# Two-layer conditioned transformer with latent attention, convolution mixer and expert-choice experts

A Trainium2 kernel in raw Bass, and a series of changes to it. Each change is traced through the code, then its result is given.

The kernel runs two layers on one core: a latent-attention mixer and a convolution mixer, each followed by a router and 16 experts that each pick 64 of 512 tokens. Five engine programs run side by side and are ordered by counting semaphores, many of them one per layer. In `mixer_out` the tensor engine forms the output projection of four 128-token tiles in alternating pairs of `PS` banks, transposes the normalized rows into banks 4 and 5 and writes router logits into bank 6. The scalar engine computes squares and roots and copies one half of `hfT`; the vector engine adds the residual, normalizes and writes the other half. The sync engine streams expert weights in four DMAs of 16 increments each, and the gpsimd engine gathers token rows and scatters expert outputs.

## The inputs

The reference program's inputs, by name, type and shape:

~~~text
x: float32 [1, 512, 1024]
c: float32 [1, 1024]
ctx: float32 [1, 256, 1024]
c_ctx: float32 [1024]
norm_mix: float32 [2, 1024]
norm_ffn: float32 [2, 1024]
ada_w: float32 [2, 1024, 6144]
ada_b: float32 [2, 6144]
mla_w_in: float32 [1, 1024, 704]
mla_q_norm: float32 [1, 384]
mla_w_qb: float32 [1, 384, 1536]
mla_kv_norm: float32 [1, 256]
mla_w_kvb: float32 [1, 256, 2048]
mla_q_gain: float32 [1, 192]
mla_k_gain: float32 [1, 192]
mla_w_out: float32 [1, 1024, 1024]
conv_w_in: float32 [1, 1024, 3072]
conv_w: float32 [1, 3, 1024]
conv_w_out: float32 [1, 1024, 1024]
router_w: float32 [2, 1024, 16]
exp_w_gate: float32 [2, 16, 1024, 1024]
exp_w_up: float32 [2, 16, 1024, 1024]
exp_w_down: float32 [2, 16, 1024, 1024]
~~~

## The kernel

This version passes the check below. Parts that the changes do not touch are left out, as marked.

~~~python
from contextlib import ExitStack
import numpy as np
import concourse.bass as bass
from concourse import mybir
F32 = mybir.dt.float32
U32 = mybir.dt.uint32
ALU = mybir.AluOpType
ACT = mybir.ActivationFunctionType
AX = mybir.AxisListType
P = 128
BANK = 512
GRID_W = 64
ROPE_THETA = 10000.0
EPS = 1e-6
EC_CAPACITY = 2
class Chain:
    def __init__(self, eng, sem):
        self.eng, self.sem, self.n = eng, sem, 0
    def link(self, ins):
        self.n = self.n + 1
        ins.then_inc(self.sem, 1)
        self.eng.wait_ge(self.sem, self.n)
def wait(eng, sem, n):
    if not (isinstance(n, int) and n <= 0):
        eng.wait_ge(sem, n)
def first_then_loop(eng, body, n, last=0):
    body(0)
    with eng.Fori(1, n - last) as i:
        body(i)
    for i in range(n - last, n):
        body(i)
def build(nc, x, c, ctx, c_ctx, norm_mix, norm_ffn, ada_w, ada_b, mla_w_in, mla_q_norm, mla_w_qb,
          mla_kv_norm, mla_w_kvb, mla_q_gain, mla_k_gain, mla_w_out, conv_w_in, conv_w, conv_w_out,
          router_w, exp_w_gate, exp_w_up, exp_w_down, ident_in, rope_in, out):
    _, T, D = x.shape
    CX = ctx.shape[1]
    KEYS = CX + T
    KC = D // P
    XT, CT = T // P, CX // P
    NT = XT + CT
    QL, KVL = mla_q_norm.shape[1], mla_kv_norm.shape[1]
    QC, KVC = QL // P, KVL // P
    QK = mla_q_gain.shape[1]
    NOPE = P
    ROPE = QK - NOPE
    RF = ROPE // 4
    HEADS = mla_w_qb.shape[2] // QK
    PAIRS = HEADS // 2
    LAT = mla_w_in.shape[2]
    VD = mla_w_kvb.shape[2] // HEADS - NOPE
    E, FF = exp_w_gate.shape[1], exp_w_gate.shape[3]
    CAP = EC_CAPACITY * T // E
    SCALE = float(QK) ** -0.5
    HALF = D // 2
    SCR = KEYS // 2
    UNITS = 6 * D // BANK
    FIRST_UNITS = 4
    assert VD == P and D == FF == 2 * BANK and T == BANK and CAP * 2 == P and D == KC * P and LAT == QL + KVL + ROPE
    es = ExitStack()
    with es:
        def sb(name, cols, dt=F32, rows=P):
            return es.enter_context(nc.sbuf_tensor(name, [rows, cols], dt))[:, :]
        def sem(name):
            return es.enter_context(nc.semaphore(name))
        R = [sb(f"ring{n}", KC * FF) for n in range(3)]
        W = sb("work", 22528)
        PS = es.enter_context(nc.psum_tensor("ps", [P, 8, BANK], F32))
# ... lines 68 to 78 left out
        NR = 127
        V_NM, V_NF, V_ADA, V_QN, V_KVN, V_GQ, V_GK, V_CONV = 0, 16, 32, 96, 99, 101, 102, 103
# ... lines 81 to 108 left out
        xn_dram = nc.dram_tensor("xn_rows", (T, D), F32, kind="Internal").ap()
        mid_dram = nc.dram_tensor("mid_rows", (T, D), F32, kind="Internal").ap()
        parts_dram = [nc.dram_tensor(f"ada_parts{L}", (UNITS, P, BANK), F32, kind="Internal").ap() for L in range(2)]
# ... lines 112 to 193 left out
        def layer_sems(*names):
            return [[sem(f"{n}{L}") for L in range(2)] for n in names]
        (mo_done, x_new, x_std, xn_ready, xnT, hf_a, hf_d, lg_done, lg_neg, lg_exp, lg_aff, affT_ps) = layer_sems(
            "mo_done", "x_new", "x_std", "xn_ready", "xnT", "hf_a", "hf_d", "lg_done", "lg_neg", "lg_exp", "lg_aff",
            "affT_ps")
        acc_stored, xn_st0, xn_st1, slots_f, slots_T, slots_ready = layer_sems(
            "acc_stored", "xn_st0_", "xn_st1_", "slots_f", "slots_T", "slots_ready")
        (wg_in, wu_in, wd_in, row_copied, row_out_ok, xs_in0, xs_in1, xs_T, xs_mod, gate_mm, up_mm, silu_ok, hid_ok, hid_T, hidT_ok,
         down_mm, y_ok, scattered) = layer_sems(
            "wg_in", "wu_in", "wd_in", "row_copied", "row_out_ok", "xs_in0_", "xs_in1_", "xs_T", "xs_mod", "gate_mm", "up_mm",
            "silu_ok", "hid_ok", "hid_T", "hidT_ok", "down_mm", "y_ok", "scattered")
        TILES = [CT + t for t in range(XT)] + list(range(CT))
        PARTS = 4
        U0, U1 = (UNITS - FIRST_UNITS) // PAIRS, UNITS // PAIRS
        UP = U0 + U1
        T_BANKS = [0, 1, 3, 4, 5]
        ADA_BANKS = [2, 6]
        LAT_BANKS = [4, 2]
        PAIR_BANKS = [0, 2, 7, 7, 7]
        K_PARTS = [(0, 8), (8, 2 * NT)]
        PROJ_BANKS = [6, 7, 1, 3]
        BEHIND = {1: 2, 4: 3, 7: 4}
        assert UP == len(PAIR_BANKS)
        def unit_of(i, q):
            return (0, FIRST_UNITS + U0 * i + q) if q < U0 else (1, U1 * i + q - U0)
        LATER = [(0, n) for n in range(FIRST_UNITS, UNITS)] + [(1, n) for n in range(UNITS)]
        def later_units(L):
            return range(FIRST_UNITS, UNITS) if L == 0 else range(UNITS, 2 * UNITS)
        def collect_bank(g):
            return 7 if g < FIRST_UNITS else 6 + g % 2
        block = es.enter_context(nc.Block())
        @block.sync
        def _(sp):
# ... lines 227 to 234 left out
            for L in range(2):
                sp.dma_start(gate_mix[L], ada_b[L:L + 1, 2 * D:3 * D].to_broadcast([P, D])).then_inc(misc_in, 16)
                for h in range(2):
                    sp.dma_start(gate_ffn[L][64 * h:64 * h + 64, :],
                                  ada_b[L:L + 1, 5 * D + HALF * h:5 * D + HALF * (h + 1)].to_broadcast([64, HALF])
                                  ).then_inc(misc_in, 16)
                sp.dma_start(router[L], router_w[L].rearrange("(k p) e -> p k e", p=P)).then_inc(misc_in, 16)
            for h in range(2):
                sp.dma_start(rope_gain[:, h, :], (mla_q_gain, mla_k_gain)[h][:, NOPE:QK].to_broadcast([P, ROPE])).then_inc(misc_in, 16)
# ... lines 244 to 250 left out
            def store_unit(i, q):
                L, n = unit_of(i, q)
                sp.wait_ge(unit_copied, UP * i + q + 1)
                sp.dma_start(parts_dram[L][n], ada_part[:, q % 2, :]).then_inc(unit_stored[q % 2], 16)
# ... lines 255 to 267 left out
            store_unit(PAIRS - 1, UP - 1)
            sp.wait_ge(unit_mm, UP * PAIRS)
            sp.dma_start(mla_out[1], mla_w_out[0, :, BANK:D].rearrange("(k p) n -> p k n", p=P)).then_inc(out_half_in, 16)
            sp.wait_ge(unit_stored[0], 16 * 3 * PAIRS)
            sp.wait_ge(unit_stored[1], 16 * 2 * PAIRS)
            def load_parts(L, n0):
                sp.dma_start(parts_sb[L], parts_dram[L][n0:UNITS].rearrange("n p c -> p n c")).then_inc(parts_in, 16)
            sp.wait_ge(proj, 10 * PAIRS)
            load_parts(0, FIRST_UNITS)
            def load_expert(w, dst, L, e, done):
                for k in range(0, KC, KC // PARTS):
                    sp.dma_start(dst[:, k:k + KC // PARTS, :],
                                 w[L, e][k * P:(k + KC // PARTS) * P, :].rearrange("(k p) n -> p k n", p=P)).then_inc(done, 16)
            def stores(L):
                for t in range(XT):
                    if L == 0 and t == XT // 2:
                        sp.wait_ge(ada_sum, 2 * UNITS)
                        load_expert(exp_w_gate, wg1, 0, 1, wg1_in)
                    if L == 1 and t == XT - 1:
                        sp.wait_ge(mo_done[1], XT)
                        load_expert(exp_w_gate, wg1, 1, 1, wg1_in)
                    sp.wait_ge(x_new[L], t + 1)
                    sp.dma_start(acc_dram[L][t * P:(t + 1) * P, :], xres[L][:, t, :]).then_inc(acc_stored[L], 16)
                    sp.wait_ge(xn_ready[L], t + 1)
                    sp.dma_start(xn_dram[t * P:(t + 1) * P, :], xnt[:, t % 2, :]).then_inc((xn_st0, xn_st1)[t % 2][L], 16)
            def expert_stream(L):
                sp.wait_ge(xs_in0[L], 16)
                load_expert(exp_w_up, wu1, L, 1, wu1_in)
                sp.wait_ge(gate_mm[L], 1)
                load_expert(exp_w_gate, wg, L, 2, wg_in[L])
                sp.wait_ge(up_mm[L], 1)
                load_expert(exp_w_up, wu, L, 2, wu_in[L])
                for e in (1, 2):
                    sp.wait_ge(down_mm[L], e)
                    load_expert(exp_w_down, wd, L, e, wd_in[L])
                with sp.Fori(3, E) as e:
                    sp.wait_ge(gate_mm[L], e)
                    load_expert(exp_w_gate, wg, L, e, wg_in[L])
                    sp.wait_ge(up_mm[L], e)
                    load_expert(exp_w_up, wu, L, e, wu_in[L])
                    sp.wait_ge(down_mm[L], e)
                    load_expert(exp_w_down, wd, L, e, wd_in[L])
            sp.wait_ge(pv_done, HEADS)
            sp.wait_ge(oT_ready, HEADS)
            sp.dma_start(xres[0], x[0].rearrange("(t p) d -> p t d", p=P)).then_inc(xres_in, 16)
            load_expert(exp_w_gate, wg, 0, 0, wg_in[0])
            sp.wait_ge(ada_sum, UNITS)
            load_parts(1, 0)
            stores(0)
            sp.wait_ge(mo_done[0], XT)
            load_expert(exp_w_up, wu, 0, 0, wu_in[0])
            load_expert(exp_w_down, wd, 0, 0, wd_in[0])
            expert_stream(0)
            def load_conv(w, dst, m, h, done):
                sp.dma_start(dst[:, :, h * HALF:(h + 1) * HALF],
                             w[0, :, m * D + h * HALF:m * D + (h + 1) * HALF].rearrange("(k p) n -> p k n", p=P)
                             ).then_inc(done, 16)
            for h in range(2):
                load_conv(conv_w_in, w_cb, 0, h, cb_in)
            sp.wait_ge(up_mm[0], E)
            sp.wait_ge(scattered[0], 16 * E)
            sp.dma_start(xres[1], mid_dram.rearrange("(t p) d -> p t d", p=P)).then_inc(xres_in, 16)
            for h in range(2):
                load_conv(conv_w_in, w_cc, 1, h, cc_in[h])
                load_conv(conv_w_in, w_cv, 2, h, cv_in[h])
            sp.dma_start(w_conv_out, conv_w_out[0].rearrange("(k p) n -> p k n", p=P)).then_inc(mixw_in[1], 16)
            sp.wait_ge(conv_mm, KC)
            load_expert(exp_w_up, wu, 1, 0, wu_in[1])
            load_expert(exp_w_down, wd, 1, 0, wd_in[1])
            stores(1)
            sp.wait_ge(acc_stored[1], 16 * XT)
            load_expert(exp_w_gate, wg, 1, 0, wg_in[1])
            expert_stream(1)
            sp.wait_ge(scattered[1], 16 * E)
        @block.tensor
        def _(pe):
            mm, tr = nc.tensor.matmul, nc.tensor.transpose
            def ada_product(u):
                b = ADA_BANKS[u % 2]
                pe.wait_ge(ada_in[u], 16)
                if u >= 2:
# ... lines 349 to 354 left out
            def ada_collect(g):
                L, n = (0, g) if g < FIRST_UNITS else LATER[g - FIRST_UNITS]
                kind, half, b = n // 2, n % 2, collect_bank(g)
                if g < FIRST_UNITS:
                    pe.wait_ge(ada_rows, g + 1)
                    part = ada_part[:, g % 2, :]
                    if g >= 1:
                        pe.wait_ge(ada_out, g)
                else:
                    pe.wait_ge(parts_in, 16 * (L + 1))
                    part = parts_sb[L][:, n - (0 if L else FIRST_UNITS), :]
                    pe.wait_ge(ada_out, g - 1)
                if kind == 2:
                    last = mm(PS[:, b, :], selx, part, start=True, stop=True)
                elif kind == 5:
                    last = mm(PS[64 * half:64 * half + 64, b, :], selx[:, 0:64], part, start=True, stop=True)
                else:
                    for q in range(4):
                        last = mm(PS[:, b, 2 * q:2 * q + 2], part[:, q * P:(q + 1) * P], sel2, start=True, stop=True)
                last.then_inc(ada_sum, 1)
            pe.wait_ge(cond_in, 48)
            pe.wait_ge(silu_c, 1)
            tr(PS[:, 7, 0:2 * KC], cond_rows[0:2 * KC, :], ident[0:2 * KC, 0:2 * KC]).then_inc(setup_T, 1)
            def input_T(g):
                b = T_BANKS[g % 5]
# ... lines 380 to 391 left out
            pe.wait_ge(vec_in, 16 * 12)
            tr(PS[:, 7, P:P + NR], vec_rows[0:NR, :], ident[0:NR, 0:NR]).then_inc(setup_T, 1)
            pe.wait_ge(consts, 4)
            pe.wait_ge(setup_out, 2)
# ... lines 396 to 434 left out
            pe.wait_ge(ada_rows, FIRST_UNITS)
            pe.wait_ge(ada_out, FIRST_UNITS)
            def pair(i):
                def unit(q):
# ... lines 439 to 529 left out
                probs_T(2 * XT - 1)
                values(1)
            first_then_loop(pe, pair, PAIRS)
            def mixer_out(L):
                pe.wait_ge(mixw_in[L], 16)
                if L == 0:
                    pe.wait_ge(oT_ready, HEADS)
                else:
                    pe.wait_ge(z_ready, KC)
                def product(t, h):
                    if L == 0 and t == 0 and h == 1:
                        pe.wait_ge(out_half_in, 16)
                    for k in range(KC):
                        last = mm(PS[:, 2 * (t % 2) + h, :], mixT[L][:, k, t * P:(t + 1) * P],
                                  w_out[L][h][:, k, :], start=k == 0, stop=k == KC - 1)
                    if h == 1:
                        last.then_inc(mo_done[L], 1)
                def rows_T(v):
                    pe.wait_ge(xn_ready[L], v + 1)
                    pe.wait_ge(hf_a[L], v)
                    pe.wait_ge(hf_d[L], v)
                    for k in range(KC):
                        last = tr(PS[:, 4 + k // 4, (k % 4) * P:(k % 4 + 1) * P], xnt[:, v % 2, k * P:(k + 1) * P], ident)
                    last.then_inc(xnT[L], 1)
                def logits(v):
                    if L == 0 and v == 0:
                        pe.wait_ge(ada_out, 2 * UNITS)
                    pe.wait_ge(hf_a[L], v + 1)
                    for k in range(KC):
                        if k == KC // 2:
                            pe.wait_ge(hf_d[L], v + 1)
                        last = mm(PS[:, 6, v * E:(v + 1) * E], hfT[:, v % 2, k * P:(k + 1) * P], router[L][:, k, :],
                                  start=k == 0, stop=k == KC - 1)
                    last.then_inc(lg_done[L], 1)
                for t in range(XT):
                    if t >= 2:
                        pe.wait_ge(x_std[L], t - 1)
                    product(t, 0)
                    if t >= 1:
                        rows_T(t - 1)
                    product(t, 1)
                    if L == 0 and t < 2:
                        for g in later_units(t):
                            ada_collect(g)
                    if t >= 1:
                        logits(t - 1)
                rows_T(XT - 1)
                logits(XT - 1)
                pe.wait_ge(lg_aff[L], 1)
                for t in range(XT):
                    last = tr(PS[0:E, 7, t * P:(t + 1) * P], aff[:, t, :], ident)
                last.then_inc(affT_ps[L], 1)
                pe.wait_ge(slots_f[L], 1)
                tr(PS[:, 7, 0:E], slots_i, ident[0:E, 0:E])
                tr(PS[:, 7, E:2 * E], slots_v, ident[0:E, 0:E]).then_inc(slots_T[L], 1)
            def experts(L):
                def rows_T(i, s):
                    pe.wait_ge((xs_in0, xs_in1)[s][L], 16 * i + 16)
                    wait(pe, xs_mod[L], 2 * i + s)
                    for q in range(4):
                        last = tr(PS[:, 4, q * P:(q + 1) * P], xs[:, s, q * P:(q + 1) * P], ident)
                    last.then_inc(xs_T[L], 1)
                def halves(bank, lhsT, w, done):
                    for k in range(KC):
                        lhs = lhsT[:, (k % 4) * P + 64 * (k // 4):(k % 4) * P + 64 * (k // 4) + 64]
                        for h in range(2):
                            last = mm(PS[64 * h:64 * h + 64, bank, :], lhs, w[:, k, h * BANK:(h + 1) * BANK],
                                      start=k == 0, stop=k == KC - 1)
                    last.then_inc(done, 1)
                def ring_loads(e):
                    return 1 if isinstance(e, int) and e == 0 else e
                def two_experts(i):
                    for s in range(2):
                        e = 2 * i + s
                        pe.wait_ge(xs_mod[L], e + 1)
                        ahead = isinstance(e, int) and e == 1
                        if ahead:
                            pe.wait_ge(wg1_in, 16 * PARTS * (L + 1))
                        else:
                            pe.wait_ge(wg_in[L], 16 * PARTS * ring_loads(e))
                        wait(pe, silu_ok[L], e)
                        halves(0, xsT[:, s, :], wg1 if ahead else wg, gate_mm[L])
                        if ahead:
                            pe.wait_ge(wu1_in, 16 * PARTS * (L + 1))
                        else:
                            pe.wait_ge(wu_in[L], 16 * PARTS * ring_loads(e))
                        wait(pe, hid_ok[L], e)
                        halves(1, xsT[:, s, :], wu1 if ahead else wu, up_mm[L])
                        if not (isinstance(e, int) and e == E - 1):
                            rows_T(i + s, 1 - s)
                        pe.wait_ge(hid_ok[L], e + 1)
                        wait(pe, hidT_ok[L], e)
                        for q in range(4):
                            last = tr(PS[:, 3, q * P:(q + 1) * P], hid[:, q * P:(q + 1) * P], ident)
                        last.then_inc(hid_T[L], 1)
                        pe.wait_ge(wd_in[L], 16 * PARTS * (e + 1))
                        pe.wait_ge(hidT_ok[L], e + 1)
                        wait(pe, y_ok[L], e)
                        halves(2, hidT, wd, down_mm[L])
                rows_T(0, 0)
                first_then_loop(pe, two_experts, E // 2, last=1)
# ... lines 631 to 654 left out
        def _(act):
# ... lines 656 to 658 left out
            act.dma_start(cond_rows[KC:2 * KC, :], c_ctx.rearrange("(k p) -> k p", p=P)).then_inc(cond_in, 16)
            act.dma_start(ident, ident_in).then_inc(cond_in, 16)
            vecs = [(V_NM, norm_mix.rearrange("a (k p) -> (a k) p", p=P)), (V_NF, norm_ffn.rearrange("a (k p) -> (a k) p", p=P)),
                    (V_QN, mla_q_norm.rearrange("a (k p) -> (a k) p", p=P)), (V_KVN, mla_kv_norm.rearrange("a (k p) -> (a k) p", p=P)),
# ... lines 663 to 678 left out
            act.wait_ge(consts, 3)
            f(stat[:, 8:8 + NT], stat[:, 0:NT], ACT.Sqrt, bias=eps, scale=1.0 / D).then_inc(std_in, 1)
            def ada_copy(u):
                act.wait_ge(ada_main, u + 1)
                if u >= 2:
                    act.wait_ge(ada_sum, u - 1)
                f(ada_part[:, u % 2, :], PS[:, ADA_BANKS[u % 2], :], ACT.Copy).then_inc(ada_rows, 1)
            for u in range(FIRST_UNITS):
                ada_copy(u)
            act.wait_ge(mod_ready, 1)
            for g in range(KC):
                act.wait_ge(inT, g + 1)
                f(hT[:, g, CX:KEYS], PS[:, T_BANKS[g % 5], :], ACT.Identity, bias=modv[0][0][:, 0, g, 0:1],
                  scale=scl[0][0][:, g, 0:1]).then_inc(inT_a, 1)
            for n, j in enumerate(TILES):
                act.wait_ge(lat_done, n + 1)
# ... lines 695 to 706 left out
                if j >= CT:
                    f(stat[:, 40 + j:41 + j], stat[:, 16 + j:17 + j], ACT.Sqrt, bias=eps, scale=1.0 / QL)
                f(stat[:, 48 + j:49 + j], stat[:, 24 + j:25 + j], ACT.Sqrt, bias=eps, scale=1.0 / KVL).then_inc(lat_std, 1)
            act.wait_ge(lat_n, NT)
            def pair(i):
                def copy_unit(q):
                    act.wait_ge(unit_mm, UP * i + q + 1)
                    wait(act, unit_stored[q % 2], 16 * ((3, 2)[q % 2] * i + q // 2))
                    f(ada_part[:, q % 2, :], PS[:, PAIR_BANKS[q], :], ACT.Copy).then_inc(unit_copied, 1)
                def take(s):
                    act.wait_ge(proj, 10 * i + s + 1)
                    dst = qtok[:, s, :] if s < XT else kvtok[:, s - XT, :]
                    f(dst, PS[:, PROJ_BANKS[s % 4], 0:dst.shape[1]], ACT.Copy).then_inc(proj_a, 1)
                take(0)
                take(2)
                act.wait_ge(proj_a, 5 * i + 2)
                act.wait_ge(proj_d, 5 * i + 2)
                f(sqq, qtok.rearrange("p t (h n) -> p (t h) n", h=2), ACT.Square).then_inc(sq_ready, 1)
                take(4)
                act.wait_ge(ss_ready, 3 * i + 1)
                f(smal[:, 40:48], smal[:, 32:40], ACT.Sqrt, bias=eps, scale=1.0 / QK).then_inc(std_ready, 1)
                copy_unit(0)
                take(6)
                def square_k(m):
                    act.wait_ge(proj_a, 5 * i + 4 + m)
                    act.wait_ge(proj_d, 5 * i + 4 + m)
                    lo, hi = K_PARTS[m]
                    f(sqk[:, lo:hi, :], kvtok.rearrange("p t (h n) -> p (t h) n", h=2)[:, lo:hi, 0:NOPE],
                      ACT.Square).then_inc(sq_ready, 1)
                def root_k(m):
                    act.wait_ge(ss_ready, 3 * i + 2 + m)
                    lo, hi = K_PARTS[m]
                    f(smal[:, 16 + lo:16 + hi], smal[:, lo:hi], ACT.Sqrt, bias=eps, scale=1.0 / QK).then_inc(std_ready, 1)
                square_k(0)
                take(8)
# ... lines 742 to 756 left out
                def take_pT(r):
                    act.wait_ge(pT_done, 8 * i + r + 1)
                    f(pT[r // XT][:, 0:4, (r % XT) * P:(r % XT + 1) * P], PS[:, 4, :].rearrange("p (a b) -> p a b", a=4),
                      ACT.Copy).then_inc(pT_a, 1)
                def take_o(j):
                    act.wait_ge(pv_done, 2 * i + j + 1)
                    f(oT[:, bass.ds(2 * i + j, 1), :].rearrange("p a t -> p (a t)"), PS[:, 6 + j, :], ACT.Copy).then_inc(oT_ready, 1)
                for r in range(2 * XT):
# ... lines 765 to 769 left out
                    f(prob[:, r % 2, :].rearrange("p (a b) -> p a b", a=2), PS[:, 2 * (r % 2):2 * (r % 2) + 2, 0:SCR], ACT.Exp,
                      bias=stat[:, 64 + r % 2:65 + r % 2], scale=SCALE,
                      accum_out=stat[:, 68 + r % 2:69 + r % 2]).then_inc(exp_done, 1)
                    if r in BEHIND:
                        copy_unit(BEHIND[r])
                take_pT(2 * XT - 1)
                take_o(1)
            first_then_loop(act, pair, PAIRS)
            def router_part(L):
                for t in range(XT):
                    act.wait_ge(x_new[L], t + 1)
                    own.link(f(PS[:, 2 * (t % 2):2 * (t % 2) + 2, :], xres[L][:, t, :].rearrange("p (a b) -> p a b", a=2), ACT.Square, accum_out=stat[:, t:t + 1]))
                    f(stat[:, 8 + t:9 + t], stat[:, t:t + 1], ACT.Sqrt, bias=eps, scale=1.0 / D).then_inc(x_std[L], 1)
                    act.wait_ge(xnT[L], t + 1)
                    act.wait_ge(mod_ready, (2, 4)[L])
                    if t >= 2:
                        act.wait_ge(lg_done[L], t - 1)
                    for k in range(KC // 2):
                        last = f(hfT[:, t % 2, k * P:(k + 1) * P], PS[:, 4, k * P:(k + 1) * P], ACT.Identity,
                                 bias=modv[L][1][:, 0, k, 0:1], scale=scl[L][1][:, k, 0:1])
                    last.then_inc(hf_a[L], 1)
                act.wait_ge(lg_neg[L], 1)
                f(probs, probs, ACT.Exp).then_inc(lg_exp[L], 1)
            def experts(L):
                def expert(e):
                    act.wait_ge(gate_mm[L], e + 1)
                    wait(act, hid_ok[L], e)
                    f(silu_a, PS[:, 0, :], ACT.Silu).then_inc(silu_ok[L], 1)
                    act.wait_ge(hid_T[L], e + 1)
                    wait(act, down_mm[L], e)
                    f(hidT, PS[:, 3, :], ACT.Copy).then_inc(hidT_ok[L], 1)
                first_then_loop(act, expert, E)
# ... lines 802 to 805 left out
            for t in range(XT):
                own.link(f(junk, xres[1][:, t, :], ACT.Square, accum_out=stat[:, t:t + 1]))
            f(stat[:, 8:8 + XT], stat[:, 0:XT], ACT.Sqrt, bias=eps, scale=1.0 / D).then_inc(std_in, 1)
            for g in range(KC):
                act.wait_ge(inT, 12 + g + 1)
                f(hT1[:, g, :], PS[:, g % 4, :], ACT.Identity, bias=modv[1][0][:, 0, g, 0:1],
                  scale=scl[1][0][:, g, 0:1]).then_inc(inT_a, 1)
            for n in range(KC):
                act.wait_ge(conv_mm, n + 1)
# ... lines 815 to 821 left out
        def _(dve):
            v = nc.vector
            own = Chain(dve, dve_step)
            v.memset(cond_T, 0.0).then_inc(consts, 1)
            v.memset(eps, EPS).then_inc(consts, 1)
            dve.wait_ge(cond_in, 48)
            v.tensor_reduce(sel2, ident.rearrange("p (a b) -> p b a", a=4)[:, 0:2, :], AX.X, ALU.add).then_inc(consts, 1)
            dve.wait_ge(consts, 3)
            v.tensor_copy(selx, sel2[:, 0:1].to_broadcast([P, P])).then_inc(consts, 1)
# ... lines 831 to 834 left out
            for j in range(NT):
                v.tensor_scalar(rows_in[:, j, :], rows_in[:, j, :], stat[:, 8 + j:9 + j], None, ALU.mult).then_inc(xn_in, 1)
            dve.wait_ge(setup_T, 2)
            v.tensor_copy(vec[:, 0:NR], PS[:, 7, P:P + NR]).then_inc(setup_out, 1)
            dve.wait_ge(setup_out, 2)
            own.link(v.tensor_tensor(gqk, vec[:, V_GQ:V_GQ + 1], vec[:, V_GK:V_GK + 1], ALU.mult))
            def col(lo, n, m):
                return vec[:, lo:lo + n].unsqueeze(2).to_broadcast([P, n, m])
            def ada_take(u):
                L, num = (0, u) if u < FIRST_UNITS else LATER[u - FIRST_UNITS]
                n, half, b = num // 2, num % 2, collect_bank(u)
                dve.wait_ge(ada_sum, u + 1)
                if n == 2:
                    g = gate_mix[L][:, half * BANK:(half + 1) * BANK]
                    v.tensor_tensor(g, PS[:, b, :], g, ALU.add).then_inc(ada_out, 1)
                elif n == 5:
                    g = gate_ffn[L][64 * half:64 * half + 64, :]
                    v.tensor_tensor(g, PS[64 * half:64 * half + 64, b, :], g, ALU.add).then_inc(ada_out, 1)
                else:
                    m, kind = n // 3, n % 3
                    v.tensor_tensor(modv[L][m][:, kind, 4 * half:4 * half + 4, :],
                                    PS[:, b, 0:8].rearrange("p (k r) -> p k r", r=2),
                                    col(V_ADA + 32 * L + 16 * m + KC * kind + 4 * half, 4, 2), ALU.add).then_inc(ada_out, 1)
                    if kind == 1 and half == 1:
                        dve.wait_ge(ada_out, u + 1)
                        v.scalar_tensor_tensor(out=scl[L][m], in0=modv[L][m][:, 1], scalar=1.0,
                                               in1=col((V_NM, V_NF)[m] + KC * L, KC, 2), op0=ALU.add,
                                               op1=ALU.mult).then_inc(mod_ready, 1)
            for u in range(FIRST_UNITS):
                ada_take(u)
            dve.wait_ge(mod_ready, 1)
            for g in range(KC, 12):
                dve.wait_ge(inT, g + 1)
# ... lines 868 to 910 left out
            STEPS_IN_PAIR = 5 + 4 * XT
            def pair(i):
                def take(s):
                    dve.wait_ge(proj, 10 * i + s + 1)
                    dst = qtok[:, s, :] if s < XT else kvtok[:, s - XT, :]
                    v.tensor_copy(dst, PS[:, PROJ_BANKS[s % 4], 0:dst.shape[1]]).then_inc(proj_d, 1)
                own.n = base + STEPS_IN_PAIR * i
                take(1)
                take(3)
                dve.wait_ge(sq_ready, 3 * i + 1)
                v.tensor_reduce(smal[:, 32:40], sqq, AX.X, ALU.add).then_inc(ss_ready, 1)
                take(5)
                dve.wait_ge(std_ready, 3 * i + 1)
# ... lines 924 to 937 left out
                def sum_k(m):
# ... lines 939 to 942 left out
                    v.tensor_tensor(ss.rearrange("p (t h) -> p t h", h=2), ss.rearrange("p (t h) -> p t h", h=2),
                                    stat[:, 32 + lo // 2:32 + hi // 2].unsqueeze(2).to_broadcast([P, (hi - lo) // 2, 2]),
                                    ALU.add).then_inc(ss_ready, 1)
                def scale_k(m):
                    lo, hi = K_PARTS[m]
                    dve.wait_ge(std_ready, 3 * i + 2 + m)
                    v.reciprocal(smal[:, 16 + lo:16 + hi], smal[:, 16 + lo:16 + hi]).then_inc(rk_ready, 1)
                    dve.wait_ge(rk_ready, 2 * i + 1 + m)
                    kk = kvtok.rearrange("p t (h n) -> p (t h) n", h=2)[:, lo:hi, 0:NOPE]
# ... lines 952 to 969 left out
                def norm(r):
                    dve.wait_ge(exp_done, 8 * i + r + 1)
                    own.link(v.reciprocal(stat[:, 70 + r % 2:71 + r % 2], stat[:, 68 + r % 2:69 + r % 2]))
                    v.tensor_scalar(prob[:, r % 2, :], prob[:, r % 2, :], stat[:, 70 + r % 2:71 + r % 2], None,
                                    ALU.mult).then_inc(p_norm, 1)
                def top(r):
                    dve.wait_ge(s_done, 8 * i + r + 1)
                    own.link(v.tensor_reduce(stat[:, 66 + r % 2:67 + r % 2], PS[:, 2 * (r % 2):2 * (r % 2) + 2, 0:SCR], AX.XY, ALU.max))
                    v.tensor_scalar(stat[:, 64 + r % 2:65 + r % 2], stat[:, 66 + r % 2:67 + r % 2], -SCALE, None,
                                    ALU.mult).then_inc(nmax, 1)
                def take_pT(r):
                    dve.wait_ge(pT_done, 8 * i + r + 1)
                    v.tensor_copy(pT[r // XT][:, 4:6, (r % XT) * P:(r % XT + 1) * P],
                                  PS[:, 5, 0:2 * P].rearrange("p (a b) -> p a b", a=2)).then_inc(pT_d, 1)
# ... lines 984 to 987 left out
                    if r >= 1:
                        take_pT(r - 1)
                norm(2 * XT - 1)
                take_pT(2 * XT - 1)
            first_then_loop(dve, pair, PAIRS)
            own.n = base + STEPS_IN_PAIR * PAIRS
            def router_part(L):
                if L == 0:
                    dve.wait_ge(xres_in, 16)
                for t in range(XT):
                    if L == 0 and t == 0:
                        for u in later_units(0):
                            ada_take(u)
                        dve.wait_ge(ada_out, UNITS)
                    dve.wait_ge(mo_done[L], t + 1)
                    own.link(v.tensor_tensor(mo_tmp.rearrange("p (a b) -> p a b", a=2), PS[:, 2 * (t % 2):2 * (t % 2) + 2, :],
                                             gate_mix[L].rearrange("p (a b) -> p a b", a=2), ALU.mult))
                    v.tensor_tensor(xres[L][:, t, :], xres[L][:, t, :], mo_tmp, ALU.add).then_inc(x_new[L], 1)
                    dve.wait_ge(x_std[L], t + 1)
                    if t >= 2:
                        dve.wait_ge(xnT[L], t - 1)
                        dve.wait_ge((xn_st0, xn_st1)[t % 2][L], 16 * (t // 2))
                    own.link(v.reciprocal(stat[:, 8 + t:9 + t], stat[:, 8 + t:9 + t]))
                    v.tensor_scalar(xnt[:, t % 2, :], xres[L][:, t, :], stat[:, 8 + t:9 + t], None, ALU.mult).then_inc(xn_ready[L], 1)
                    if L == 0 and t == 1:
                        for u in later_units(1):
                            ada_take(u)
                        dve.wait_ge(mod_ready, 4)
                    dve.wait_ge(xnT[L], t + 1)
                    if t >= 2:
                        dve.wait_ge(lg_done[L], t - 1)
                    for k in range(KC // 2, KC):
                        last = v.tensor_scalar(hfT[:, t % 2, k * P:(k + 1) * P], PS[:, 5, (k - 4) * P:(k - 3) * P],
                                               scl[L][1][:, k, 0:1], modv[L][1][:, 0, k, 0:1], ALU.mult, ALU.add)
                    last.then_inc(hf_d[L], 1)
                p4 = probs.rearrange("p (t e) -> p t e", e=E)
                l4 = PS[:, 6, 0:XT * E].rearrange("p (t e) -> p t e", e=E)
                dve.wait_ge(lg_done[L], XT)
                own.link(v.tensor_reduce(stat[:, 80:80 + XT], l4, AX.X, ALU.max))
                v.tensor_tensor(p4, l4, stat[:, 80:80 + XT].unsqueeze(2).to_broadcast([P, XT, E]), ALU.subtract).then_inc(lg_neg[L], 1)
                dve.wait_ge(lg_exp[L], 1)
                own.link(v.tensor_reduce(stat[:, 84:84 + XT], p4, AX.X, ALU.add))
                own.link(v.reciprocal(stat[:, 88:88 + XT], stat[:, 84:84 + XT]))
                v.tensor_tensor(aff, p4, stat[:, 88:88 + XT].unsqueeze(2).to_broadcast([P, XT, E]), ALU.mult).then_inc(lg_aff[L], 1)
                dve.wait_ge(affT_ps[L], 1)
                own.link(v.tensor_copy(affT[:, 0:T], PS[0:E, 7, :]))
                for r in range(CAP // 8):
                    now, nxt = (affT[:, (r + m) % 2 * T:((r + m) % 2 + 1) * T] for m in range(2))
                    best = top_v[:, 8 * r:8 * r + 8]
                    own.link(v.max(best, now))
                    v.max_index(top_i[:, 8 * r:8 * r + 8], best, now)
                    if r < CAP // 8 - 1:
                        own.link(v.match_replace(nxt, best, now, -1.0))
                    else:
                        own.link(v.tensor_copy(slots_v[:, 0:CAP], top_v))
                v.tensor_copy(slots_v[:, CAP:P], top_v)
                v.tensor_scalar(slots_i[:, 0:CAP], top_i, 2.0, None, ALU.mult)
                own.link(v.tensor_scalar(slots_i[:, CAP:P], top_i, 2.0, 1.0, ALU.mult, ALU.add))
                dve.sem_inc(slots_f[L], 1)
                dve.wait_ge(slots_T[L], 1)
                v.tensor_copy(row_no, PS[:, 7, 0:E])
                v.tensor_copy(gate_e, PS[:, 7, E:2 * E]).then_inc(slots_ready[L], 1)
            def experts(L):
                A, B = scl[L][1], modv[L][1]
                def modulate(e, s):
                    dve.wait_ge(xs_T[L], e + 1)
                    a = A[:, :, 0].rearrange("p (h q) -> p q h", h=2).unsqueeze(3).to_broadcast([P, 4, 2, CAP])
                    b = B[:, 0, :, 0].rearrange("p (h q) -> p q h", h=2).unsqueeze(3).to_broadcast([P, 4, 2, CAP])
                    own.link(v.tensor_tensor(xs_m.rearrange("p (q h m) -> p q h m", q=4, h=2),
                                             PS[:, 4, :].rearrange("p (q h m) -> p q h m", q=4, h=2), a, ALU.mult))
                    v.tensor_tensor(xsT[:, s, :].rearrange("p (q h m) -> p q h m", q=4, h=2),
                                    xs_m.rearrange("p (q h m) -> p q h m", q=4, h=2), b, ALU.add).then_inc(xs_mod[L], 1)
                def two_experts(i):
                    own.n = base + 2 * i
                    for s in range(2):
                        e = 2 * i + s
                        dve.wait_ge(silu_ok[L], e + 1)
                        dve.wait_ge(up_mm[L], e + 1)
                        wait(dve, hid_T[L], e)
                        v.tensor_tensor(hid, silu_a, PS[:, 1, :], ALU.mult).then_inc(hid_ok[L], 1)
                        if not (isinstance(e, int) and e == E - 1):
                            modulate(e + 1, 1 - s)
                        dve.wait_ge(down_mm[L], e + 1)
                        wait(dve, scattered[L], 16 * (e - 1))
                        v.scalar_tensor_tensor(out=y_s[:, s, :], in0=PS[:, 2, :], scalar=gate_e[:, bass.ds(e, 1)],
                                               in1=gate_ffn[L], op0=ALU.mult, op1=ALU.mult).then_inc(y_ok[L], 1)
                modulate(0, 0)
                base = own.n
                first_then_loop(dve, two_experts, E // 2, last=1)
                own.n = base + E - 1
# ... lines 1078 to 1081 left out
            for t in range(XT):
                v.tensor_scalar(xnc[:, t, :], xres[1][:, t, :], stat[:, 8 + t:9 + t], None, ALU.mult).then_inc(xn_in, 1)
            v.memset(u_pad[:, 0:1], 0.0)
            own.link(v.memset(u_pad[:, T + 1:T + 2], 0.0))
# ... lines 1086 to 1098 left out
        def _(pool):
# ... lines 1100 to 1103 left out
            def pair(i):
# ... lines 1105 to 1111 left out
                own.link(g.tensor_tensor(t8[1], q5[:, :, :, 0, :], c8[1], ALU.mult))
                g.tensor_tensor(o5[:, :, :, 1, :], t8[0], t8[1], ALU.add).then_inc(qrot_p, 1)
                pool.wait_ge(rk_ready, 2 * i + 2)
                g.tensor_tensor(kr_s.rearrange("p t (h n) -> p t h n", h=2),
# ... lines 1116 to 1120 left out
            def experts(L):
                xn_half = xn_dram.rearrange("t (h d) -> (t h) d", h=2)
                acc_half = acc_dram[L].rearrange("t (h d) -> (t h) d", h=2)
                def gather(e, s):
                    g.tensor_copy(row_in[s], row_no[:, bass.ds(e, 1)]).then_inc(row_copied[L], 1)
                    pool.wait_ge(row_copied[L], e + 1)
                    pool.sem_inc(turn, 1)
                    g.indirect_dma_start(out=xs[:, s, :], out_offset=None, in_=xn_half,
                                         in_offset=bass.IndirectOffsetOnAxis(ap=row_in[s], axis=0)
                                         ).then_inc((xs_in0, xs_in1)[s][L], 16)
                def two_experts(i):
                    for s in range(2):
                        e = 2 * i + s
                        if not (isinstance(e, int) and e >= E - 2):
                            pool.wait_ge(xs_T[L], e + 1)
                            gather(e + 2, s)
                        wait(pool, scattered[L], 16 * e)
                        g.tensor_copy(row_out, row_no[:, bass.ds(e, 1)]).then_inc(row_out_ok[L], 1)
                        pool.wait_ge(row_out_ok[L], e + 1)
                        pool.wait_ge(y_ok[L], e + 1)
                        pool.sem_inc(turn, 1)
                        g.indirect_dma_start(out=acc_half, out_offset=bass.IndirectOffsetOnAxis(ap=row_out, axis=0),
                                             in_=y_s[:, s, :], in_offset=None, compute_op=ALU.add).then_inc(scattered[L], 16)
                pool.wait_ge(slots_ready[L], 1)
                pool.wait_ge(acc_stored[L], 16 * XT)
                pool.wait_ge(xn_st0[L], 16 * XT // 2)
                pool.wait_ge(xn_st1[L], 16 * XT // 2)
                gather(0, 0)
                gather(1, 1)
                first_then_loop(pool, two_experts, E // 2, last=1)
            experts(0)
            experts(1)
_INS = ["x", "c", "ctx", "c_ctx", "norm_mix", "norm_ffn", "ada_w", "ada_b", "mla_w_in", "mla_q_norm", "mla_w_qb",
        "mla_kv_norm", "mla_w_kvb", "mla_q_gain", "mla_k_gain", "mla_w_out", "conv_w_in", "conv_w", "conv_w_out",
        "router_w", "exp_w_gate", "exp_w_up", "exp_w_down"]
def rope_tables(tokens, freqs):
    n = np.arange(tokens)
    pos = np.stack([n // GRID_W, n % GRID_W], axis=-1).astype(np.float32)
    inv = np.float32(ROPE_THETA) ** (-np.arange(freqs, dtype=np.float32) / np.float32(freqs))
    ang = (pos[:, :, None] * inv).astype(np.float32).reshape(tokens, 2 * freqs)
    return np.stack([np.cos(ang), np.sin(ang)]).astype(np.float32)
def kernel(**inputs):
# ... lines 1163 to 1169 left out
    for name, a in host.items():
        arrays[f"in_{name}_dram"] = a
        args.append(nc.dram_tensor(f"in_{name}_dram", a.shape, mybir.dt.from_np(a.dtype), kind="ExternalInput").ap())
    args.append(nc.dram_tensor("out_0_dram", host["x"].shape, F32, kind="ExternalOutput").ap())
# ... lines 1174 to 1177 left out
~~~

## The check

Each version is built for the chip and then run in the instruction-level simulator with its race detector on. The run must end, and the outputs must be finite and agree with the reference within bounds. A version can fail by a data race (a PSUM bank conflict among them), a semaphore race, a deadlock, NaN or inf, wrong values, a read of memory that it has not written, or a refusal by the build. The simulator fills memory that was never written with NaN and refuses most reads of bytes that still belong to an earlier tile.

## Change 1, to the kernel above

~~~diff
--- before.py
+++ after.py
@@ -776,18 +776,21 @@
                 take_o(1)
             first_then_loop(act, pair, PAIRS)
             def router_part(L):
-                for t in range(XT):
-                    act.wait_ge(x_new[L], t + 1)
-                    own.link(f(PS[:, 2 * (t % 2):2 * (t % 2) + 2, :], xres[L][:, t, :].rearrange("p (a b) -> p a b", a=2), ACT.Square, accum_out=stat[:, t:t + 1]))
-                    f(stat[:, 8 + t:9 + t], stat[:, t:t + 1], ACT.Sqrt, bias=eps, scale=1.0 / D).then_inc(x_std[L], 1)
-                    act.wait_ge(xnT[L], t + 1)
-                    act.wait_ge(mod_ready, (2, 4)[L])
-                    if t >= 2:
-                        act.wait_ge(lg_done[L], t - 1)
-                    for k in range(KC // 2):
-                        last = f(hfT[:, t % 2, k * P:(k + 1) * P], PS[:, 4, k * P:(k + 1) * P], ACT.Identity,
-                                 bias=modv[L][1][:, 0, k, 0:1], scale=scl[L][1][:, k, 0:1])
-                    last.then_inc(hf_a[L], 1)
+                for t in range(XT + 1):
+                    if t < XT:
+                        act.wait_ge(x_new[L], t + 1)
+                        own.link(f(PS[:, 2 * (t % 2):2 * (t % 2) + 2, :], xres[L][:, t, :].rearrange("p (a b) -> p a b", a=2), ACT.Square, accum_out=stat[:, t:t + 1]))
+                        f(stat[:, 8 + t:9 + t], stat[:, t:t + 1], ACT.Sqrt, bias=eps, scale=1.0 / D).then_inc(x_std[L], 1)
+                    if t >= 1:
+                        w = t - 1
+                        act.wait_ge(xnT[L], w + 1)
+                        act.wait_ge(mod_ready, (2, 4)[L])
+                        if w >= 2:
+                            act.wait_ge(lg_done[L], w - 1)
+                        for k in range(KC // 2):
+                            last = f(hfT[:, w % 2, k * P:(k + 1) * P], PS[:, 4, k * P:(k + 1) * P], ACT.Identity,
+                                     bias=modv[L][1][:, 0, k, 0:1], scale=scl[L][1][:, k, 0:1])
+                        last.then_inc(hf_a[L], 1)
                 act.wait_ge(lg_neg[L], 1)
                 f(probs, probs, ACT.Exp).then_inc(lg_exp[L], 1)
             def experts(L):
~~~

On the scalar engine, `router_part` now runs the Square and Sqrt of tile t before copying tile t-1 into `hfT`, with one extra iteration. Two things are to be checked: whether the waits on `x_new[L]`, `xnT[L]` and `hf_a[L]` can all be met with the tensor and vector engines' order unchanged, and whether each Square writes its two `PS` banks only between the vector engine's read and the next product.

`XT` is 4, so the scalar loop makes five trips: trips 0 to 3 raise `x_std[L]`, trips 1 to 4 raise `hf_a[L]`. For t from 1 to 3, trip t needs `x_new[L]` at t + 1, which rests on `xnT[L]` at t and `mo_done[L]` at t + 1. `mixer_out` gives both in iteration t, by `rows_T(t - 1)` and `product(t, 1)`. `rows_T(t - 1)` asks for `xn_ready[L]` at t and `hf_a[L]` at t - 1, both reachable after scalar trip t - 1. `logits(t - 1)`, which wants `hf_a[L]` at t, comes after `product(t, 1)`. Trip 4 needs `rows_T(3)`, which asks for `hf_a[L]` at 3, raised in trip 3. Every wait can be met.

`product(t, h)` fills bank 2 * (t % 2) + h. The vector multiply reads both banks under `own.link`, then the add raises `x_new[L]`, which the Square awaits. Tile t + 2 is the next product there; it waits for `x_std[L]` at t + 1, raised by the Sqrt behind the Square's `own.link`. Each Square lies between read and product.

Verdict: it passes the check.

Result: the version passed the check.

## Change 2, on top of change 1

~~~diff
--- before.py
+++ after.py
@@ -997,32 +997,36 @@
             def router_part(L):
                 if L == 0:
                     dve.wait_ge(xres_in, 16)
-                for t in range(XT):
+                for t in range(XT + 1):
                     if L == 0 and t == 0:
                         for u in later_units(0):
                             ada_take(u)
                         dve.wait_ge(ada_out, UNITS)
-                    dve.wait_ge(mo_done[L], t + 1)
-                    own.link(v.tensor_tensor(mo_tmp.rearrange("p (a b) -> p a b", a=2), PS[:, 2 * (t % 2):2 * (t % 2) + 2, :],
-                                             gate_mix[L].rearrange("p (a b) -> p a b", a=2), ALU.mult))
-                    v.tensor_tensor(xres[L][:, t, :], xres[L][:, t, :], mo_tmp, ALU.add).then_inc(x_new[L], 1)
-                    dve.wait_ge(x_std[L], t + 1)
-                    if t >= 2:
-                        dve.wait_ge(xnT[L], t - 1)
-                        dve.wait_ge((xn_st0, xn_st1)[t % 2][L], 16 * (t // 2))
-                    own.link(v.reciprocal(stat[:, 8 + t:9 + t], stat[:, 8 + t:9 + t]))
-                    v.tensor_scalar(xnt[:, t % 2, :], xres[L][:, t, :], stat[:, 8 + t:9 + t], None, ALU.mult).then_inc(xn_ready[L], 1)
+                    if t < XT:
+                        dve.wait_ge(mo_done[L], t + 1)
+                        own.link(v.tensor_tensor(mo_tmp.rearrange("p (a b) -> p a b", a=2), PS[:, 2 * (t % 2):2 * (t % 2) + 2, :],
+                                                 gate_mix[L].rearrange("p (a b) -> p a b", a=2), ALU.mult))
+                        v.tensor_tensor(xres[L][:, t, :], xres[L][:, t, :], mo_tmp, ALU.add).then_inc(x_new[L], 1)
                     if L == 0 and t == 1:
                         for u in later_units(1):
                             ada_take(u)
                         dve.wait_ge(mod_ready, 4)
-                    dve.wait_ge(xnT[L], t + 1)
-                    if t >= 2:
-                        dve.wait_ge(lg_done[L], t - 1)
-                    for k in range(KC // 2, KC):
-                        last = v.tensor_scalar(hfT[:, t % 2, k * P:(k + 1) * P], PS[:, 5, (k - 4) * P:(k - 3) * P],
-                                               scl[L][1][:, k, 0:1], modv[L][1][:, 0, k, 0:1], ALU.mult, ALU.add)
-                    last.then_inc(hf_d[L], 1)
+                    if t >= 1:
+                        w = t - 1
+                        dve.wait_ge(xnT[L], w + 1)
+                        if w >= 2:
+                            dve.wait_ge(lg_done[L], w - 1)
+                        for k in range(KC // 2, KC):
+                            last = v.tensor_scalar(hfT[:, w % 2, k * P:(k + 1) * P], PS[:, 5, (k - 4) * P:(k - 3) * P],
+                                                   scl[L][1][:, k, 0:1], modv[L][1][:, 0, k, 0:1], ALU.mult, ALU.add)
+                        last.then_inc(hf_d[L], 1)
+                    if t < XT:
+                        dve.wait_ge(x_std[L], t + 1)
+                        if t >= 2:
+                            dve.wait_ge(xnT[L], t - 1)
+                            dve.wait_ge((xn_st0, xn_st1)[t % 2][L], 16 * (t // 2))
+                        own.link(v.reciprocal(stat[:, 8 + t:9 + t], stat[:, 8 + t:9 + t]))
+                        v.tensor_scalar(xnt[:, t % 2, :], xres[L][:, t, :], stat[:, 8 + t:9 + t], None, ALU.mult).then_inc(xn_ready[L], 1)
                 p4 = probs.rearrange("p (t e) -> p t e", e=E)
                 l4 = PS[:, 6, 0:XT * E].rearrange("p (t e) -> p t e", e=E)
                 dve.wait_ge(lg_done[L], XT)
~~~

On the vector engine, `router_part` now adds tile t into `xres[L]`, then modulates tile t-1 into `hfT`, then normalizes tile t into `xnt`. Two things are to be checked: whether the waits among `mo_done[L]`, `xnT[L]`, `hf_d[L]` and `xn_ready[L]` form no cycle with `mixer_out`, and whether `ada_take` over `later_units(1)` needs nothing that is signalled only by the steps now placed after it.

With `XT` at 4 the vector loop makes five trips: trips 0 to 3 raise `x_new[L]` and `xn_ready[L]`, trips 1 to 4 raise `hf_d[L]` to 4. Trip t, from 1 to 3, waits for `mo_done[L]` at t + 1 and `xnT[L]` at t; `product(t, 1)` and `rows_T(t - 1)` supply them in iteration t. `rows_T(t - 1)` asks for `xn_ready[L]` at t and `hf_d[L]` at t - 1, both raised by trip t - 1. Trip 4 waits on `rows_T(3)`, which asks for 4 and 3, raised by trip 3. The `lg_done[L]` counts 1 and 2 come from `logits(0)` and `logits(1)`, issued before `rows_T(2)` and `rows_T(3)`. No circle arises.

`ada_take` for units 12 to 23 waits on `ada_sum` from `ada_collect`, which follows `product(1, 1)` and asks for `parts_in` at 32 and `ada_out` at g - 1. `load_parts(1, 0)` starts once `ada_sum` is 12. The steps behind the takes raise `hf_d[0]` to 1 and `xn_ready[0]` to 2, awaited by `logits(0)` and `rows_T(1)`, both behind `ada_collect(23)`. The takes need neither.

Verdict: it passes the check.

Result: the version passed the check.

## Change 3, to the kernel above

~~~diff
--- before.py
+++ after.py
@@ -204,6 +204,7 @@
             "silu_ok", "hid_ok", "hid_T", "hidT_ok", "down_mm", "y_ok", "scattered")
         TILES = [CT + t for t in range(XT)] + list(range(CT))
         PARTS = 4
+        LOWER, UPPER = range(PARTS // 2), range(PARTS // 2, PARTS)
         U0, U1 = (UNITS - FIRST_UNITS) // PAIRS, UNITS // PAIRS
         UP = U0 + U1
         T_BANKS = [0, 1, 3, 4, 5]
@@ -274,8 +275,8 @@
                 sp.dma_start(parts_sb[L], parts_dram[L][n0:UNITS].rearrange("n p c -> p n c")).then_inc(parts_in, 16)
             sp.wait_ge(proj, 10 * PAIRS)
             load_parts(0, FIRST_UNITS)
-            def load_expert(w, dst, L, e, done):
-                for k in range(0, KC, KC // PARTS):
+            def load_expert(w, dst, L, e, done, parts=range(PARTS)):
+                for k in (m * KC // PARTS for m in parts):
                     sp.dma_start(dst[:, k:k + KC // PARTS, :],
                                  w[L, e][k * P:(k + KC // PARTS) * P, :].rearrange("(k p) n -> p k n", p=P)).then_inc(done, 16)
             def stores(L):
@@ -292,7 +293,7 @@
                     sp.dma_start(xn_dram[t * P:(t + 1) * P, :], xnt[:, t % 2, :]).then_inc((xn_st0, xn_st1)[t % 2][L], 16)
             def expert_stream(L):
                 sp.wait_ge(xs_in0[L], 16)
-                load_expert(exp_w_up, wu1, L, 1, wu1_in)
+                load_expert(exp_w_up, wu1, L, 1, wu1_in, LOWER if L else range(PARTS))
                 sp.wait_ge(gate_mm[L], 1)
                 load_expert(exp_w_gate, wg, L, 2, wg_in[L])
                 sp.wait_ge(up_mm[L], 1)
@@ -311,6 +312,7 @@
             sp.wait_ge(oT_ready, HEADS)
             sp.dma_start(xres[0], x[0].rearrange("(t p) d -> p t d", p=P)).then_inc(xres_in, 16)
             load_expert(exp_w_gate, wg, 0, 0, wg_in[0])
+            load_expert(exp_w_up, wu, 0, 0, wu_in[0], UPPER)
             sp.wait_ge(ada_sum, UNITS)
             load_parts(1, 0)
             stores(0)
@@ -334,9 +336,11 @@
             sp.wait_ge(conv_mm, KC)
             load_expert(exp_w_up, wu, 1, 0, wu_in[1])
             load_expert(exp_w_down, wd, 1, 0, wd_in[1])
+            load_expert(exp_w_gate, wg, 1, 0, wg_in[1], LOWER)
+            load_expert(exp_w_up, wu1, 1, 1, wu1_in, UPPER)
             stores(1)
             sp.wait_ge(acc_stored[1], 16 * XT)
-            load_expert(exp_w_gate, wg, 1, 0, wg_in[1])
+            load_expert(exp_w_gate, wg, 1, 0, wg_in[1], UPPER)
             expert_stream(1)
             sp.wait_ge(scattered[1], 16 * E)
         @block.tensor
@@ -1003,16 +1007,16 @@
                     own.link(v.tensor_tensor(mo_tmp.rearrange("p (a b) -> p a b", a=2), PS[:, 2 * (t % 2):2 * (t % 2) + 2, :],
                                              gate_mix[L].rearrange("p (a b) -> p a b", a=2), ALU.mult))
                     v.tensor_tensor(xres[L][:, t, :], xres[L][:, t, :], mo_tmp, ALU.add).then_inc(x_new[L], 1)
+                    if L == 0 and t == 1:
+                        for u in later_units(1):
+                            ada_take(u)
+                        dve.wait_ge(mod_ready, 4)
                     dve.wait_ge(x_std[L], t + 1)
                     if t >= 2:
                         dve.wait_ge(xnT[L], t - 1)
                         dve.wait_ge((xn_st0, xn_st1)[t % 2][L], 16 * (t // 2))
                     own.link(v.reciprocal(stat[:, 8 + t:9 + t], stat[:, 8 + t:9 + t]))
                     v.tensor_scalar(xnt[:, t % 2, :], xres[L][:, t, :], stat[:, 8 + t:9 + t], None, ALU.mult).then_inc(xn_ready[L], 1)
-                    if L == 0 and t == 1:
-                        for u in later_units(1):
-                            ada_take(u)
-                        dve.wait_ge(mod_ready, 4)
                     dve.wait_ge(xnT[L], t + 1)
                     if t >= 2:
                         dve.wait_ge(lg_done[L], t - 1)
~~~

Expert weight loads gain a `parts` argument and some halves are issued earlier, while `ada_take` over `later_units(1)` moves ahead of the `x_std` wait. Two things are to be checked: whether the increments issued on `wu_in[0]` agree with the counts that `two_experts` awaits for each load, and whether the bytes of `wu`, `wg` and `wu1` loaded early have no remaining reader or writer at that point.

`PARTS` is 4 and `load_expert` adds 16 per part, so a whole load adds 64 and a half adds 32. On `wu_in[0]` the sync engine first issues `UPPER`, 32, and after `mo_done[0]` the whole load `load_expert(exp_w_up, wu, 0, 0, wu_in[0])`, 64: six DMAs and 96 increments, all meant for expert 0. The tensor engine waits for `16 * PARTS * ring_loads(e)`, which is 64 at e = 0. Four of the six meet that wait. In issue order these are `UPPER` and parts 0 and 1, with parts 2 and 3 still to come. The Trainium skill's page "DMA: Bandwidth & Descriptors" says completion is not FIFO per issuing engine, and that a later DMA's early engine completions can fill the count of a shared semaphore, so increments of parts 2 and 3 can also help to reach 64 while k = 0 to 3 of `wu` have not all landed.

The half of `wu` loaded early therefore still has a writer: the whole load writes its rows again while `halves(1, ...)` may already read them. The other splits balance: `wg_in[1]` gets 32 + 32 and `wu1_in` 64 + 32 + 32. The count on `wu_in[0]` alone makes the wait ambiguous, a semaphore race.

Verdict: it fails with a semaphore race.

Result: the version failed with a semaphore race.

~~~text
SemaphoreRace: PE (I-1561) waits for semaphore $219 wu_in0 >= 64, which can be met by SP (I-242) (incremented it to 48), SP (I-243) (incremented it to 64) and also by SP (I-244) (incremented it to 80), SP (I-245) (incremented it to 96): on hardware the wait may pass after either.
~~~

## Change 4, to the kernel above

~~~diff
--- before.py
+++ after.py
@@ -552,8 +552,6 @@
                         last = tr(PS[:, 4 + k // 4, (k % 4) * P:(k % 4 + 1) * P], xnt[:, v % 2, k * P:(k + 1) * P], ident)
                     last.then_inc(xnT[L], 1)
                 def logits(v):
-                    if L == 0 and v == 0:
-                        pe.wait_ge(ada_out, 2 * UNITS)
                     pe.wait_ge(hf_a[L], v + 1)
                     for k in range(KC):
                         if k == KC // 2:
~~~

The tensor engine's wait for `ada_out` to reach `2 * UNITS` before the first `logits` call of layer 0 is removed. Two things are to be checked: whether the remaining waits order `logits(0)` writing `PS` bank 6 after the last `ada_take` read of that bank, and whether `hf_a[0]` and `hf_d[0]` at 1 imply anything about `ada_take` over `later_units(1)`.

`collect_bank(g)` is `6 + g % 2` for g from 4 up, so units 4, 6 and on to 22 use bank 6. `ada_collect(23)`, in bank 7, waits for `ada_out` at g - 1 = 22, which covers takes 0 to 21. `logits(0)` follows it, and its matmuls write `PS[:, 6, 0:16]` on all 128 partitions. Take 22, unit 10 of layer 1, reads partitions 0 to 63 of bank 6 into `gate_ffn[1]` and raises `ada_out` to 23, a count that nothing in `logits(0)` awaits now.

Two waits remain there: `hf_a[0]` at 1 and, at k = 4, `hf_d[0]` at 1. The scalar engine raises the first after `xnT[0]` at 1 and `mod_ready` at 2, a count reached by take 9. The vector engine raises the second at the end of tile 0, while takes 12 to 23 stand in tile 1. Neither says anything about take 22, whose own wait, `ada_sum` at 23, covers the tensor engine only through `ada_collect(22)`. The logits write and the read of bank 6 are unordered, and the write can destroy sixteen gate columns before they are read: a data race.

Verdict: it fails with a data race.

Result: the version failed with a data race.

~~~text
PsumBankConflict: PSUM bank conflict (core 0): DVE READ(ps) and the earlier PE WRITE(ps) both use PSUM bank 6, partitions 0-31, and nothing orders them: the earlier instruction is PE instruction #1050 and engine DVE is only synchronized with PE instructions through #1041. Two engines may not access one 2048-byte PSUM bank within the same 32-partition quadrant at the same time, reads included and whether or not their bytes overlap (here partitions 0-127 on PE and 0-63 on DVE): the bank is one single-ported RAM per partition and the hardware does not arbitrate. On trn2 the NEFF runs to completion and NRT reports TRAINIUM_NC_ERROR_TYPE_PSUM_COLLISION (NRT_EXEC_COMPLETED_WITH_ERR, code 1004), a colliding read can return corrupted data and a colliding Activation or DVE write is mostly dropped; measured for every pairing of a PE write, an Activation read or write and a DVE read or write in one block, clean across quadrants and across banks. Order the two with a semaphore wait, or put them on different banks. (neuron-cc's scheduler fences such pairs, in a pass concourse does not run; Tile serializes the accesses to each PSUM bank.)
[cut]
~~~

## Change 5, on top of change 2

~~~diff
--- before.py
+++ after.py
@@ -204,6 +204,7 @@
             "silu_ok", "hid_ok", "hid_T", "hidT_ok", "down_mm", "y_ok", "scattered")
         TILES = [CT + t for t in range(XT)] + list(range(CT))
         PARTS = 4
+        LOWER, UPPER = range(PARTS // 2), range(PARTS // 2, PARTS)
         U0, U1 = (UNITS - FIRST_UNITS) // PAIRS, UNITS // PAIRS
         UP = U0 + U1
         T_BANKS = [0, 1, 3, 4, 5]
@@ -536,45 +537,37 @@
                     pe.wait_ge(oT_ready, HEADS)
                 else:
                     pe.wait_ge(z_ready, KC)
-                def product(t, h):
-                    if L == 0 and t == 0 and h == 1:
-                        pe.wait_ge(out_half_in, 16)
-                    for k in range(KC):
-                        last = mm(PS[:, 2 * (t % 2) + h, :], mixT[L][:, k, t * P:(t + 1) * P],
-                                  w_out[L][h][:, k, :], start=k == 0, stop=k == KC - 1)
-                    if h == 1:
+                for t in range(XT + 2):
+                    if t < XT:
+                        if t >= 2:
+                            pe.wait_ge(x_std[L], t - 1)
+                        for h in range(2):
+                            if L == 0 and t == 0 and h == 1:
+                                pe.wait_ge(out_half_in, 16)
+                            for k in range(KC):
+                                last = mm(PS[:, 2 * (t % 2) + h, :], mixT[L][:, k, t * P:(t + 1) * P],
+                                          w_out[L][h][:, k, :], start=k == 0, stop=k == KC - 1)
                         last.then_inc(mo_done[L], 1)
-                def rows_T(v):
-                    pe.wait_ge(xn_ready[L], v + 1)
-                    pe.wait_ge(hf_a[L], v)
-                    pe.wait_ge(hf_d[L], v)
-                    for k in range(KC):
-                        last = tr(PS[:, 4 + k // 4, (k % 4) * P:(k % 4 + 1) * P], xnt[:, v % 2, k * P:(k + 1) * P], ident)
-                    last.then_inc(xnT[L], 1)
-                def logits(v):
-                    if L == 0 and v == 0:
-                        pe.wait_ge(ada_out, 2 * UNITS)
-                    pe.wait_ge(hf_a[L], v + 1)
-                    for k in range(KC):
-                        if k == KC // 2:
-                            pe.wait_ge(hf_d[L], v + 1)
-                        last = mm(PS[:, 6, v * E:(v + 1) * E], hfT[:, v % 2, k * P:(k + 1) * P], router[L][:, k, :],
-                                  start=k == 0, stop=k == KC - 1)
-                    last.then_inc(lg_done[L], 1)
-                for t in range(XT):
-                    if t >= 2:
-                        pe.wait_ge(x_std[L], t - 1)
-                    product(t, 0)
-                    if t >= 1:
-                        rows_T(t - 1)
-                    product(t, 1)
                     if L == 0 and t < 2:
                         for g in later_units(t):
                             ada_collect(g)
-                    if t >= 1:
-                        logits(t - 1)
-                rows_T(XT - 1)
-                logits(XT - 1)
+                    if 1 <= t <= XT:
+                        v = t - 1
+                        pe.wait_ge(xn_ready[L], v + 1)
+                        pe.wait_ge(hf_a[L], v)
+                        pe.wait_ge(hf_d[L], v)
+                        for k in range(KC):
+                            last = tr(PS[:, 4 + k // 4, (k % 4) * P:(k % 4 + 1) * P], xnt[:, v % 2, k * P:(k + 1) * P], ident)
+                        last.then_inc(xnT[L], 1)
+                    if 2 <= t <= XT + 1:
+                        v = t - 2
+                        pe.wait_ge(hf_a[L], v + 1)
+                        for k in range(KC):
+                            if k == KC // 2:
+                                pe.wait_ge(hf_d[L], v + 1)
+                            last = mm(PS[:, 6, v * E:(v + 1) * E], hfT[:, v % 2, k * P:(k + 1) * P], router[L][:, k, :],
+                                      start=k == 0, stop=k == KC - 1)
+                        last.then_inc(lg_done[L], 1)
                 pe.wait_ge(lg_aff[L], 1)
                 for t in range(XT):
                     last = tr(PS[0:E, 7, t * P:(t + 1) * P], aff[:, t, :], ident)
~~~

`mixer_out` becomes one loop with logits two tiles behind the product, the `ada_out` wait before the first logits is dropped, and `LOWER` and `UPPER` are defined. Two things are to be checked: whether the wait on `xn_ready[0]` orders the first logits write to `PS` bank 6 after the last `ada_take` read there, and whether the `lg_done[L]` waits guarding `hfT` can all be met.

Even units from 4 up pass through bank 6, so the last `ada_take` read there is `ada_take(22)`, in vector trip 1. That trip runs takes 12 to 23, then writes `hfT` for tile 0, then ends with the `tensor_scalar` that raises `xn_ready[0]` to 2. The Trainium skill's page "PSUM — Partial Sum Buffer" gives the vector engine a strict FIFO queue, so that count follows the read. The logits of v = 0 stand in iteration 2, behind the transposes of v = 1, whose `pe.wait_ge(xn_ready[L], v + 1)` asks for 2. The first logits write to bank 6 is ordered.

Both writers of `hfT` wait for `xnT[L]` at w + 1 and, from w = 2, for `lg_done[L]` at w - 1: counts 1 and 2. Logits 0 in iteration 2 precede the transposes of v = 2 in iteration 3; logits 1 in iteration 3 precede those of v = 3 in iteration 4. They need `hf_a[L]` and `hf_d[L]` at 1 and 2, raised by trips 1 and 2, which ask for no `lg_done[L]`. These waits can be met. `LOWER` and `UPPER` are plain ranges and issue no instruction.

Verdict: it passes the check.

Result: the version passed the check.

## Change 6, on top of change 2

~~~diff
--- before.py
+++ after.py
@@ -536,45 +536,37 @@
                     pe.wait_ge(oT_ready, HEADS)
                 else:
                     pe.wait_ge(z_ready, KC)
-                def product(t, h):
-                    if L == 0 and t == 0 and h == 1:
-                        pe.wait_ge(out_half_in, 16)
-                    for k in range(KC):
-                        last = mm(PS[:, 2 * (t % 2) + h, :], mixT[L][:, k, t * P:(t + 1) * P],
-                                  w_out[L][h][:, k, :], start=k == 0, stop=k == KC - 1)
-                    if h == 1:
+                for t in range(XT + 2):
+                    if t < XT:
+                        if t >= 2:
+                            pe.wait_ge(x_std[L], t - 1)
+                        for h in range(2):
+                            if L == 0 and t == 0 and h == 1:
+                                pe.wait_ge(out_half_in, 16)
+                            for k in range(KC):
+                                last = mm(PS[:, 2 * (t % 2) + h, :], mixT[L][:, k, t * P:(t + 1) * P],
+                                          w_out[L][h][:, k, :], start=k == 0, stop=k == KC - 1)
                         last.then_inc(mo_done[L], 1)
-                def rows_T(v):
-                    pe.wait_ge(xn_ready[L], v + 1)
-                    pe.wait_ge(hf_a[L], v)
-                    pe.wait_ge(hf_d[L], v)
-                    for k in range(KC):
-                        last = tr(PS[:, 4 + k // 4, (k % 4) * P:(k % 4 + 1) * P], xnt[:, v % 2, k * P:(k + 1) * P], ident)
-                    last.then_inc(xnT[L], 1)
-                def logits(v):
-                    if L == 0 and v == 0:
-                        pe.wait_ge(ada_out, 2 * UNITS)
-                    pe.wait_ge(hf_a[L], v + 1)
-                    for k in range(KC):
-                        if k == KC // 2:
-                            pe.wait_ge(hf_d[L], v + 1)
-                        last = mm(PS[:, 6, v * E:(v + 1) * E], hfT[:, v % 2, k * P:(k + 1) * P], router[L][:, k, :],
-                                  start=k == 0, stop=k == KC - 1)
-                    last.then_inc(lg_done[L], 1)
-                for t in range(XT):
-                    if t >= 2:
-                        pe.wait_ge(x_std[L], t - 1)
-                    product(t, 0)
-                    if t >= 1:
-                        rows_T(t - 1)
-                    product(t, 1)
                     if L == 0 and t < 2:
                         for g in later_units(t):
                             ada_collect(g)
-                    if t >= 1:
-                        logits(t - 1)
-                rows_T(XT - 1)
-                logits(XT - 1)
+                    if 1 <= t <= XT:
+                        v = t - 1
+                        pe.wait_ge(xn_ready[L], v + 1)
+                        pe.wait_ge(hf_a[L], v)
+                        pe.wait_ge(hf_d[L], v)
+                        for k in range(KC):
+                            last = tr(PS[:, 4 + k // 4, (k % 4) * P:(k % 4 + 1) * P], xnt[:, v % 2, k * P:(k + 1) * P], ident)
+                        last.then_inc(xnT[L], 1)
+                    if 2 <= t <= XT + 1:
+                        v = t - 2
+                        pe.wait_ge(hf_a[L], v + 1)
+                        for k in range(KC):
+                            if k == KC // 2:
+                                pe.wait_ge(hf_d[L], v + 1)
+                            last = mm(PS[:, 6, v * E:(v + 1) * E], hfT[:, v % 2, k * P:(k + 1) * P], router[L][:, k, :],
+                                      start=k == 0, stop=k == KC - 1)
+                        last.then_inc(lg_done[L], 1)
                 pe.wait_ge(lg_aff[L], 1)
                 for t in range(XT):
                     last = tr(PS[0:E, 7, t * P:(t + 1) * P], aff[:, t, :], ident)
~~~

`mixer_out` becomes one loop running product t, transposes of tile t-1 and logits of tile t-2, without the `ada_out` wait before the first logits. Two things are to be checked: whether every `ada_take` read of `PS` bank 6 is ordered before the first logits matmul, and whether `ada_collect`, now ahead of the transposes of tile t-1, can finish on what the vector engine has by then signalled.

Take u, from 4 up, reads bank `6 + u % 2`, so bank 6 is read for even units up to 22. Takes 12 to 23 stand in vector trip 1 ahead of the `hfT` write that raises `hf_d[0]` to 1, and the Trainium skill's page "PSUM — Partial Sum Buffer" gives that engine a strict FIFO queue. The first logits, v = 0, come in iteration 2, behind transposes that wait for `hf_d[0]` at 1 and `xn_ready[0]` at 2. Every `ada_take` read of bank 6 comes before them.

Collects 12 to 23 in iteration 1 ask for `ada_out` at g - 1, 11 to 22, and `parts_in` at 32; `load_parts(1, 0)` follows the wait for `ada_sum` at 12, reached in iteration 0. Vector trip 0 waits on `mo_done[0]` and `x_std[0]` at 1, with no `xnT[0]`. Trip 1 reaches its takes after `mo_done[0]` at 2, raised by the last matmul of tile 1's product, before the collects. The takes thus feed the collects. Only afterwards does trip 1 wait for `xnT[0]` at 1, from transposes that ask for `xn_ready[0]` at 1, raised in trip 0.

Verdict: it passes the check.

Result: the version passed the check.
